# A change to a kernel

A Trainium2 kernel in Tile for eight cores. Each change is traced through the code before it is run; then its result is given, and at the end why.

## The inputs

From the reference program:

~~~python
D_MODEL = 1024
BATCH = 1
SEQ = 512
DEPTH = 1
MIX = D_MODEL // 2
GM_CHUNK = 128
GM_GROUPS = 4
GM_GW = MIX // GM_GROUPS
CONV_WIDTH = 4
LRU_BLOCKS = 8
LRU_BW = MIX // LRU_BLOCKS
LRU_C = 8.0
N_HEADS = 8
HEAD_DIM = MIX // N_HEADS
N_KV = 2
HPG = N_HEADS // N_KV
CMP_LEN = 32
CMP_STRIDE = 16
SLC_LEN = 64
SLC_TOPN = 8
WIN = 512
Q_BLOCK = 128
NSA_Q = N_HEADS * HEAD_DIM
NSA_KV = N_KV * HEAD_DIM
POOL_WINDOWS = (2, 4, 8, 16)
POOL_GROUPS = len(POOL_WINDOWS)
POOL_GW = MIX // POOL_GROUPS
N_BRANCH = 4
N_GROUPS = 4
EXPERTS_PER_GROUP = 4
N_EXPERTS = N_GROUPS * EXPERTS_PER_GROUP
EXPERT_TOPK = 2
D_EXPERT = D_MODEL // 2
EPS = 1e-6
NEG_INF = -1e30
FORCE_SCORE = 1e6
IN_SPLITS = (MIX, MIX, MIX, MIX, NSA_Q, 6 * NSA_KV, 3 * N_HEADS, MIX, N_BRANCH * D_MODEL)
N_IN = sum(IN_SPLITS)
kernel_name = 'hybrid_gated_mixers_hier_moe'
_gather_bg = jax.vmap(jax.vmap(_gather_blocks))
~~~

The reference program's inputs, by name, type and shape, before any split over the cores:

~~~text
x: bfloat16 [1, 512, 1024]
norm1_g: bfloat16 [1, 1024]
w_in: bfloat16 [1, 1024, 7960]
gm_norm_g: bfloat16 [1, 512]
gm_ws: bfloat16 [1, 4, 128, 128]
gm_b: bfloat16 [1, 4, 128]
conv_w: bfloat16 [1, 4, 512]
conv_b: bfloat16 [1, 512]
lru_wa: bfloat16 [1, 8, 64, 64]
lru_ba: bfloat16 [1, 512]
lru_wx: bfloat16 [1, 8, 64, 64]
lru_bx: bfloat16 [1, 512]
lru_lambda: bfloat16 [1, 512]
cmp_pe: bfloat16 [1, 2, 32, 64]
cmp_w1: bfloat16 [1, 2, 2, 2048, 64]
cmp_w2: bfloat16 [1, 2, 2, 64, 64]
pool_w: bfloat16 [1, 4, 128, 128]
pool_scale: bfloat16 [1, 512]
w_branch: bfloat16 [1, 4, 512, 1024]
w_out: bfloat16 [1, 1024, 1024]
norm2_g: bfloat16 [1, 1024]
router_w_group: bfloat16 [1, 1024, 4]
router_b_group: bfloat16 [1, 4]
router_w_expert: bfloat16 [1, 1024, 16]
router_b_expert: bfloat16 [1, 16]
moe_w_gate: bfloat16 [1, 16, 1024, 512]
moe_w_up: bfloat16 [1, 16, 1024, 512]
moe_w_down: bfloat16 [1, 16, 512, 1024]
final_norm_g: bfloat16 [1024]
~~~

## The kernel

This version passes the check below.

~~~python
import ml_dtypes
import numpy as np
import concourse.bass as bass
from concourse import mybir
BF = mybir.dt.bfloat16
F16 = mybir.dt.float16
F32 = mybir.dt.float32
ACT = mybir.ActivationFunctionType
ALU = mybir.AluOpType
X = mybir.AxisListType.X
ALL = ("core_a", "core_b", "hbm")
QUAD = ("core_a", "core_b")
GROUPS = [list(range(8))]
EPS = 1e-6
NEG = -1e30
OFF = 1000.0
def input_shard_spec():
    return {
        "x": (None, ALL, None),
        "gm_norm_g": (None, ALL),
        "gm_ws": (None, QUAD, None, None),
        "gm_b": (None, QUAD, None),
        "conv_w": (None, None, ALL),
        "conv_b": (None, ALL),
        "lru_wa": (None, ALL, None, None),
        "lru_ba": (None, ALL),
        "lru_wx": (None, ALL, None, None),
        "lru_bx": (None, ALL),
        "lru_lambda": (None, ALL),
        "cmp_w1": (None, None, "core_a", None, None),
        "cmp_w2": (None, None, "core_a", None, None),
        "pool_w": (None, QUAD, None, "hbm"),
        "pool_scale": (None, ALL),
        "w_branch": (None, None, None, ALL),
    }
def const_tables():
    i = np.arange(128)
    eye = (i[:, None] == i[None, :]).astype(np.float32)
    diag = np.where(i[None, :] <= i[:, None], 0.0, NEG)
    t = (np.arange(4)[None, :, None] * 128 + i[:, None, None])
    n = np.arange(32)[None, None, :]
    cmask = np.where((16 * n + 31 <= t) & (n < 31), 0.0, NEG).reshape(128, 128)
    before = (i[:, None] < i[None, :]).astype(np.float32)
    upto = (i[:, None] <= i[None, :]).astype(np.float32)
    cb = np.concatenate([eye, diag, cmask, before, np.ones((128, 128)), upto], 1)
    iota = np.broadcast_to(i[None, :] - OFF, (128, 128))
    ch = np.concatenate([eye, iota], 1)
    pair = (i[:, None] % 64 == i[None, :] % 64).astype(np.float32)
    valid = (t[:, :, 0] >= 31).astype(np.float32)
    quad = (i[:, None] // 4 == i[None, :] // 4).astype(np.float32)
    cf = np.concatenate([pair, valid, quad], 1)
    pools = []
    for w in (2, 4, 8, 16):
        s, tt = i[:, None], i[None, :]
        inside = (s <= tt) & (s > tt - w)
        first = inside / np.minimum(tt + 1, w) - eye
        later = inside / w - eye
        corner = (s - 128 > tt - w) / w
        pools.append(np.concatenate([first, later, corner], 1))
    return (
        cb.astype(ml_dtypes.bfloat16),
        ch.astype(np.float16),
        cf.astype(np.float32),
        np.stack(pools).astype(np.float16),
    )
def kernel(tc, ins, outs):
    nc = tc.nc
    V, A, P, G, S = nc.vector, nc.scalar, nc.tensor, nc.gpsimd, nc.sync
    ins = {k: v[:] for k, v in ins.items()}
    out = outs[0]
    tb, th, tf, tp = const_tables()
    t_cb = nc.inline_tensor(tb, name="const_bf16")
    t_ch = nc.inline_tensor(th, name="const_f16")
    t_cf = nc.inline_tensor(tf, name="const_f32")
    t_cp = nc.inline_tensor(tp, name="const_pool")
    ET = mybir.EngineType
    SYNC = mybir.DependencyInfo(mybir.DependencyClass.Sync, mybir.DependencyReason.DATA)
    with (
        tc.manual_schedule(engines={ET.PE, ET.Activation, ET.DVE, ET.Pool, ET.SP}),
        tc.sbuf_pool(name="sb", bufs=1) as sb,
    ):
        def st(name, shape, dt, tag=None):
            return sb.tile(shape, dt, name=name, tag=tag or name)
        pending, issued = [], []
        def queue(dst, src):
            pending.append((dst, src))
        def pump(n, after=None, depth=800):
            for _ in range(min(n, len(pending))):
                dst, src = pending.pop(0)
                size = 1
                for d in dst.shape:
                    size *= d
                d = S.dma_start(out=dst, in_=src)
                if after is not None:
                    tc.add_manual_dep(d.ins, after.ins.name, SYNC, reason="pace the weight loads")
                ahead = size / 512
                for kb, prev in reversed(issued):
                    ahead += kb
                    if ahead > depth:
                        tc.add_manual_dep(d.ins, prev.ins.name, SYNC, reason="pace the weight loads")
                        break
                issued.append((size / 512, d))
        psp = tc.psum_pool(name="ps", bufs=1)
        psp_pool = psp.__enter__()
        def pt_(tag, shape, dt=F32):
            return psp_pool.tile(shape, dt, name="ps" + tag, tag=tag, bufs={"s": 4, "t": 1, "o": 1, "b": 2}[tag])
        x_sb = st("x_sb", [128, 512], BF)
        for h in range(2):
            S.dma_start(out=x_sb[64 * h : 64 * h + 64], in_=ins["x"][0, :, 512 * h : 512 * h + 512])
        pid = S.partition_id()
        cb = st("cb", [128, 768], BF)
        ch = st("ch", [128, 256], F16)
        cf = st("cf", [128, 260], F32)
        idb, dmask, cmask = cb[:, 0:128], cb[:, 128:256], cb[:, 256:384]
        before, ones, upto = cb[:, 384:512], cb[:, 512:640], cb[:, 640:768]
        idh, iota = ch[:, 0:128], ch[:, 128:256]
        pair, valid, quad = cf[:, 0:128], cf[:, 128:132], cf[:, 132:260]
        perm = st("perm", [128, 2, 2, 128], F32)
        hc = st("hc", [128, 5], F32)
        V.memset(hc[:, 0:1], -0.5)
        V.memset(hc[:, 1:2], EPS)
        V.memset(hc[:, 2:4], 1.0)
        V.memset(hc[:, 4:5], EPS / 256)
        nhalf, epsc, epsu = hc[:, 0:1], hc[:, 1:2], hc[:, 4:5]
        A.activation(out=hc[:, 3:4], in_=hc[:, 2:3], func=ACT.Sqrt)
        A.dma_start(out=cf[:], in_=t_cf[:, :])
        def gain(name, src, eng):
            g = st(name, [128, 512], BF)
            for h in range(2):
                eng.dma_start(
                    out=g[64 * h : 64 * h + 64], in_=src[:, 512 * h : 512 * h + 512].to_broadcast([64, 512])
                )
            return g
        g1 = gain("g1", ins["norm1_g"], A)
        A.dma_start(out=ch[:], in_=t_ch[:, :])
        hi = slice(64, 128)
        rec = st("rec", [128, 515], F16)
        hid = st("hid", [128, 32], F16)
        vcD = st("vcD", [128, 4, 64], F16)
        prm = st("prm", [10, 128], BF)
        G.memset(rec[hi, 0:3], 0.0)
        G.memset(hid[:, 31:32], 0.0)
        G.memset(prm[:], 0.0)
        G.memset(vcD[:], 0.0)
        G.memset(perm[:], 0.0)
        w1 = st("w1", [128, 32, 128], BF)
        V.memset(w1[0:64, :, 64:128], 0.0)
        V.memset(w1[64:128, :, 0:64], 0.0)
        win = ins["w_in"][0].rearrange("(k p) n -> p k n", p=128)
        wT = st("wT", [128, 8, 4, 2, 64], BF)
        wM = st("wM", [128, 8, 324], BF)
        wmg = st("wmg", [128, 8, 4, 128], BF)
        kvg = S.snap((pid // 4) * 64)
        c64 = S.snap(pid * 64)
        c128 = S.snap(pid * 128)
        def wload(dst, base, var, n):
            queue(dst, win[:, :, bass.ds(var + base, n)])
        wload(wT[:, :, 1, 0], 2048, c64, 64)
        wload(wT[:, :, 1, 1], 1536, c64, 64)
        wload(wT[:, :, 2, 0], 2560 + 256, kvg, 64)
        wload(wT[:, :, 2, 1], 2560 + 512, kvg, 64)
        pump(4, depth=9999)
        queue(cb[:], t_cb[:, :])
        pump(1, depth=9999)
        per = st("per", [32, 2, 64], BF)
        ws = st("ws", [128, 128], BF)
        wax = st("wax", [128, 2, 64], BF)
        wload(wM[:, :, 0:64], 2560 + 384, kvg, 64)
        wload(wM[:, :, 64:128], 2560 + 640, kvg, 64)
        wload(wM[:, :, 128:192], 512, c64, 64)
        wload(wM[:, :, 192:320], 3352, S.snap((pid // 2) * 128), 128)
        wload(wM[:, :, 320:323], 3328, S.snap(pid * 3), 3)
        queue(wax[hi, 0], ins["lru_wa"][0, 0])
        queue(wax[hi, 1], ins["lru_wx"][0, 0])
        queue(ws[:], ins["gm_ws"][0, 0])
        queue(per[:], ins["cmp_pe"][0].rearrange("c l d -> l c d"))
        wload(wT[:, :, 3, 0], 2560, kvg, 64)
        wload(wT[:, :, 3, 1], 2560 + 128, kvg, 64)
        for c in range(2):
            queue(w1[64 * c : 64 * c + 64, :, 64 * c : 64 * c + 64], ins["cmp_w1"][0, c, 0].rearrange("(l d) e -> d l e", d=64))
        w2 = st("w2", [128, 64], BF)
        queue(w2[:], ins["cmp_w2"][0].rearrange("c g e d -> (c g e) d"))
        wload(wT[:, :, 0, 0], 0, c64, 64)
        wload(wT[:, :, 0, 1], 1024, c64, 64)
        pband = st("pband", [128, 384], F16)
        queue(pband[:], t_cp[bass.ds(S.snap(pid // 2), 1)].rearrange("o p f -> (o p) f"))
        pw = st("pw", [128, 64], BF)
        queue(pw[:], ins["pool_w"][0, 0])
        gb = st("gb", [64, 128], BF)
        queue(gb[:], ins["gm_b"][0].to_broadcast([64, 128]))
        for n in (3, 1, 0, 2):
            wload(wmg[:, :, n], 3864 + 1024 * n, c128, 128)
        wb = st("wb", [128, 4, 4, 128], BF)
        for n in (3, 1, 0, 2):
            queue(wb[:, n], ins["w_branch"][0, n].rearrange("(p q) d -> p q d", q=4))
        n_mix = len(pending)
        wo = st("wo", [128, 8, 1024], BF)
        wov = ins["w_out"][0].rearrange("(k p) d -> p k d", p=128)
        for k in range(8):
            queue(wo[:, k : k + 1], wov[:, k : k + 1])
        n_out = len(pending) - n_mix
        g2 = st("g2", [128, 512], BF)
        g3 = st("g3", [128, 256], BF)
        for h in range(2):
            queue(g2[64 * h : 64 * h + 64], ins["norm2_g"][:, 512 * h : 512 * h + 512].to_broadcast([64, 512]))
        for c in range(4):
            queue(g3[c:128:4], ins["final_norm_g"].unsqueeze(0)[:, 256 * c : 256 * c + 256].to_broadcast([32, 256]))
        wr = st("wr", [128, 8, 20], BF)
        queue(wr[:, :, 0:4], ins["router_w_group"][0].rearrange("(k p) g -> p k g", p=128))
        queue(wr[:, :, 4:20], ins["router_w_expert"][0].rearrange("(k p) g -> p k g", p=128))
        br = st("br", [64, 20], BF)
        queue(br[:, 0:4], ins["router_b_group"].to_broadcast([64, 4]))
        queue(br[:, 4:20], ins["router_b_expert"].to_broadcast([64, 16]))
        n_small = len(pending) - n_mix - n_out
        wg = st("wg", [128, 2, 8, 512], BF)
        wu = st("wu", [128, 2, 8, 512], BF)
        wd = st("wd", [128, 2, 4, 1024], BF)
        e0, e1 = S.snap(pid * 2), S.snap(pid * 2 + 1)
        ev = [bass.ds(e0, 1), bass.ds(e1, 1)]
        for e in range(2):
            for w, nm in ((wg, "moe_w_gate"), (wu, "moe_w_up")):
                v = ins[nm][0, ev[e]].rearrange("o (k p) f -> p (o k) f", p=128)
                for k in range(0, 8, 2):
                    queue(w[:, e, k : k + 2], v[:, k : k + 2])
        for e in range(2):
            v = ins["moe_w_down"][0, ev[e]].rearrange("o (k p) f -> p (o k) f", p=128)
            for k in range(4):
                queue(wd[:, e, k : k + 1], v[:, k : k + 1])
        def rms(srcs, tag, tot, scale=1.0, hidden=None, up=1.0, pairs=pair):
            sq = st("sq" + tag, [128, 512], F32, "sq")
            ss = st("ss" + tag, [128, len(srcs)], F32)
            w = srcs[0].shape[1]
            for j, src in enumerate(srcs):
                A.activation(
                    out=sq[:, w * j : w * j + w], in_=src, func=ACT.Square, scale=scale, accum_out=ss[:, j : j + 1]
                )
            for j in range(len(srcs)):
                P.matmul(tot[:], pairs, ss[:, j : j + 1], start=j == 0, stop=j == len(srcs) - 1)
            if hidden:
                hidden()
            rs = st("rs" + tag, [128, 2], F32)
            A.activation(out=rs[:, 0:1], in_=tot[:], func=ACT.Sqrt, scale=1.0 / 1024 / up**2, bias=epsc if up == 1.0 else epsu)
            V.reciprocal(rs[:, 1:2], rs[:, 0:1])
            return rs[:, 1:2]
        hn = st("hn", [128, 512], F16)
        rs1 = rms([x_sb[:]], "1", pt_("s", [128, 1]))
        V.scalar_tensor_tensor(hn[:], x_sb[:], rs1, g1[:], ALU.mult, ALU.mult)
        hp = pt_("s", [128, 4, 128], F16)
        for k in range(4):
            P.transpose(hp[:, k], hn[:, 128 * k : 128 * k + 128], idh)
        hT = st("hT", [128, 8, 64], F16)
        for j, nm in enumerate(("conv_b", "lru_ba", "lru_bx", "lru_lambda")):
            A.dma_start(out=prm[4 + j : 5 + j, 64:128], in_=ins[nm])
        A.dma_start(out=prm[0:4, 64:128], in_=ins["conv_w"][0])
        A.dma_start(out=prm[8:9, 0:64], in_=ins["gm_norm_g"])
        A.dma_start(out=prm[9:10, 0:64], in_=ins["pool_scale"])
        A.activation(out=hc[:, 3:4], in_=hc[:, 2:3], func=ACT.Softplus)
        ready = V.tensor_copy(
            out=hT[:].rearrange("p (h k) t -> p k h t", h=2), in_=hp[:].rearrange("p k (h t) -> p k h t", h=2)
        )
        H = st("H", [128, 8, 8, 64], F16)
        with tc.collective(replica_groups=GROUPS, shared_outs=[H[:]], sems=2) as cc:
            incs = [
                cc.remote_dma_broadcast_einops(
                    H[:, 4 * j : 4 * j + 4], hT[:, 4 * j : 4 * j + 4], remote_sem=cc.sems[j],
                    repeat="R p k f -> S p k R f",
                )
                for j in range(2)
            ]
            for j in range(2):
                cc.wait_inc(cc.sems[j], incs[j], acquire=[H[:, 4 * j : 4 * j + 4]])
        Hk = [H[:, k].rearrange("p r t -> p (r t)") for k in range(8)]
        warm = pt_("t", [128, 256])
        for k in range(14):
            P.matmul(warm[:], idh, ch[:], start=True, stop=True)
        pump(n_mix, after=ready)
        def proj(j, p=None, ks=range(8)):
            p = p or pt_("b", [128, 512])
            for k in ks:
                P.matmul(p[:], wT[:, k, j].rearrange("p a b -> p (a b)"), Hk[k], start=k == 0, stop=k == 7)
            return p
        pB = proj(1, ks=range(4))
        pC = proj(2, ks=range(4))
        proj(1, pB, range(4, 8))
        qT = st("qT", [128, 512], F16)
        A.mul(qT[0:64], pB[0:64], 0.125)
        V.tensor_copy(out=qT[64:128], in_=qT[0:64])
        A.copy(out=rec[hi, 3:515], in_=pB[hi])
        prp = pt_("s", [128, 10], BF)
        P.transpose(prp[:], prm[:], idb[0:10, 0:10])
        lf = st("lf", [128, 10], F32)
        V.tensor_copy(out=lf[:], in_=prp[:])
        lb = st("lb", [128, 5], F32)
        V.tensor_scalar(lb[hi, 0:2], lf[hi, 5:7], 0.5, None, ALU.mult)
        A.activation(out=lb[hi, 2:3], in_=lf[hi, 7:8], func=ACT.Softplus, scale=-1.0)
        cw = st("cw", [128, 4, 64], BF)
        V.tensor_tensor(
            cw[hi], idb[hi, 64:128].unsqueeze(1).to_broadcast([64, 4, 64]),
            lf[hi, 0:4].unsqueeze(2).to_broadcast([64, 4, 64]), ALU.mult,
        )
        V.tensor_scalar(lb[hi, 3:4], lb[hi, 2:3], -4.0, None, ALU.mult)
        V.tensor_scalar(lb[hi, 4:5], lb[hi, 2:3], 4.0, None, ALU.mult)
        gmn, psc = lf[0:64, 8:9], lf[0:64, 9:10]
        A.activation(out=hc[:, 3:4], in_=hc[:, 2:3], func=ACT.Exp)
        proj(2, pC, range(4, 8))
        kT = st("kT", [128, 512], F16)
        V.tensor_copy(out=kT[:], in_=pC[:])
        yT = pt_("o", [64, 512])
        nmx = st("nmx", [128, 4, 2], F32)
        rsum = st("rsum", [128, 4, 3], F32)
        coef = st("coef", [128, 4, 3], F32)
        gt = st("gt", [128, 4, 3], F32)
        M = st("M", [128, 4, 324], F16)
        sS, pr, pT = {}, {}, {}
        def scores(i):
            n = 128 * (i + 1)
            sS[i] = [pt_("s", [128, 512]) for a in range(2)]
            for a in range(2):
                lo = slice(64 * a, 64 * a + 64)
                P.matmul(
                    sS[i][a][:, 0:n], qT[lo, 128 * i : n], kT[lo, 0:n], start=True, stop=False, skip_group_check=True
                )
            for a in range(2):
                P.matmul(sS[i][a][:, n - 128 : n], idb, dmask, start=False, stop=True, skip_group_check=True)
            for a in range(2):
                V.tensor_reduce(nmx[:, i, a : a + 1], sS[i][a][:, 0:n], X, ALU.max, negate=True)
        def expo(i):
            n = 128 * (i + 1)
            pr[i] = [sb.tile([128, 512], F16, name="pr%d" % a, bufs=2) for a in range(2)]
            for a in range(2):
                A.activation(
                    out=pr[i][a][:, 0:n], in_=sS[i][a][:, 0:n], func=ACT.Exp, bias=nmx[:, i, a : a + 1],
                    accum_out=rsum[:, i, 1 + a : 2 + a],
                )
        def gates(i):
            A.activation(out=gt[:, i], in_=M[:, i, 320:323], func=ACT.Tanh, scale=0.5)
        def weigh(i):
            n = 128 * (i + 1)
            V.reciprocal(coef[:, i, 1:3], rsum[:, i, 1:3])
            V.scalar_tensor_tensor(coef[:, i, 1:3], gt[:, i, 1:3], 1.0, coef[:, i, 1:3], ALU.add, ALU.mult)
            for a in range(2):
                V.tensor_scalar(pr[i][a][:, 0:n], pr[i][a][:, 0:n], coef[:, i, 1 + a : 2 + a], None, ALU.mult)
        def flip(i, eng):
            tp = pt_("t", [128, 2, 4, 128], F16)
            for a in range(2):
                for j in range(i + 1):
                    P.transpose(tp[:, a, j], pr[i][a][:, 128 * j : 128 * j + 128], idh)
            pT[i] = sb.tile([128, 2, 4, 128], F16, name="pT", bufs=2)
            (A.copy if eng is A else V.tensor_copy)(out=pT[i][:, :, 0 : i + 1], in_=tp[:, :, 0 : i + 1])
        P.matmul(yT[:], vcD[:, 0], Hk[0], start=True, stop=False, skip_group_check=True)
        def pv(i):
            for a in range(2):
                for j in range(i + 1):
                    P.matmul(
                        yT[:, 128 * i : 128 * i + 128], M[:, j, 64 * a : 64 * a + 64], pT[i][:, a, j],
                        start=False, stop=False, skip_group_check=True,
                    )
        def tokens(i, eng):
            p = pt_("b", [128, 324])
            for k in range(8):
                P.matmul(p[:, 0:323], Hk[k][:, 128 * i : 128 * i + 128], wM[:, k, 0:323], start=k == 0, stop=k == 7)
            (A.copy if eng is A else V.tensor_copy)(out=M[:, i, 0:323], in_=p[:, 0:323])
        tg = [st("tg%d" % n, [128, 512], F16) for n in range(4)]
        gate_ps = {}
        def branch_gate(n, tag="b", act=True):
            p = pt_(tag, [128, 512])
            for k in range(8):
                P.matmul(p[:], wmg[:, k, n], Hk[k], start=k == 0, stop=k == 7)
            gate_ps[n] = p
            if act:
                gate_tanh(n)
        def gate_tanh(n):
            A.activation(out=tg[n][:], in_=gate_ps[n][:], func=ACT.Tanh, scale=0.5)
        xcp = pt_("b", [128, 512])
        for k in range(4):
            P.matmul(xcp[hi], cw[hi, k], rec[hi, k : k + 512], start=k == 0, stop=k == 3)
        xc = st("xc", [128, 512], F16)
        A.activation(out=xc[hi], in_=xcp[hi], func=ACT.Identity, bias=lf[hi, 4:5])
        scores(0)
        scores(1)
        expo(0)
        tokens(0, V)
        expo(1)
        rp, ip = pt_("b", [128, 512]), pt_("b", [128, 512])
        P.matmul(rp[hi], wax[hi, 0], xc[hi], start=True, stop=True)
        P.matmul(ip[hi], wax[hi, 1], xc[hi], start=True, stop=True)
        tr, ti = st("tr", [128, 512], F32), st("ti", [128, 512], F32)
        A.activation(out=tr[hi], in_=rp[hi], func=ACT.Tanh, bias=lb[hi, 0:1], scale=0.5)
        A.activation(out=ti[hi], in_=ip[hi], func=ACT.Tanh, bias=lb[hi, 1:2], scale=0.5)
        gates(0)
        weigh(0)
        scores(2)
        tokens(1, V)
        flip(0, V)
        expo(2)
        gates(1)
        weigh(1)
        la, lt = st("la", [128, 512], F32), st("lt", [128, 512], F32)
        A.activation(out=la[hi], in_=tr[hi], func=ACT.Exp, bias=lb[hi, 3:4], scale=lb[hi, 3:4])
        A.activation(out=lt[hi], in_=tr[hi], func=ACT.Tanh, bias=lb[hi, 4:5], scale=lb[hi, 4:5])
        a2 = st("a2", [128, 512], F32)
        G.tensor_tensor(a2[hi], la[hi], la[hi], ALU.mult)
        G.tensor_tensor(a2[hi], a2[hi], lt[hi], ALU.mult)
        G.tensor_tensor(a2[hi], a2[hi], lt[hi], ALU.add)
        scores(3)
        tokens(2, V)
        pv(0)
        flip(1, V)
        V.scalar_tensor_tensor(ti[hi], ti[hi], 1.0, xc[hi], ALU.add, ALU.mult)
        gates(2)
        weigh(2)
        expo(3)
        pD = proj(3)
        kc = st("kc", [128, 2, 32, 16], F16)
        pDv = pD[:].rearrange("p (n l) -> p n l", l=16)
        A.copy(out=kc[:, 0, 0:31], in_=pDv[:, 0:31])
        V.tensor_copy(out=kc[:, 1, 0:31], in_=pDv[:, 1:32])
        pv(1)
        flip(2, V)
        wsp = pt_("s", [128, 128], BF)
        P.transpose(wsp[:], ws[:], idb)
        wsT = st("wsT", [128, 128], BF)
        pep = pt_("s", [128, 32], BF)
        P.transpose(pep[:], per[:].rearrange("l c d -> l (c d)"), idb[0:32, 0:32])
        V.tensor_copy(out=kc[:, :, 31], in_=pep[:].rearrange("p (j l) -> p j l", j=2))
        V.tensor_tensor(wsT[:], wsp[:], upto, ALU.mult)
        for x in range(2):
            for c in range(2):
                V.tensor_copy(
                    out=perm[:, x, c].rearrange("k (t h c) -> k h t c", h=2, c=2)[:, :, :, c],
                    in_=idh.rearrange("k (h x t) -> k h x t", h=2, x=2)[:, :, x],
                )
        tokens(3, V)
        pv(2)
        A.activation(out=a2[hi], in_=a2[hi], func=ACT.Sqrt)
        hq = pt_("s", [128, 512])
        for l in range(32):
            P.matmul(hq[:, 0:32], w1[:, l], kc[:, l // 16, :, l % 16], start=l == 0, stop=l == 31)
        pA = proj(0)
        hb = st("hb", [128, 1], F32)
        V.tensor_copy(out=hb[:], in_=hq[:, 31:32])
        A.activation(out=hid[:, 0:31], in_=hq[:, 0:31], func=ACT.Gelu_apprx_tanh, bias=hb[:])
        gates(3)
        weigh(3)
        vg = st("vg", [128, 4, 64], F16)
        A.activation(out=vg[:], in_=M[:, :, 128:192], func=ACT.Gelu_apprx_tanh)
        flip(3, V)
        pdp = pt_("b", [128, 512])
        for i in range(4):
            sl = slice(128 * i, 128 * i + 128)
            xd = M[:, i, 192:320]
            P.matmul(pdp[:, sl], xd, pband[:, 0:128] if i == 0 else pband[:, 128:256], start=True, stop=i == 0)
            if i:
                P.matmul(pdp[:, sl], M[:, i - 1, 192:320], pband[:, 256:384], start=False, stop=True)
        kcp = pt_("s", [128, 512])
        P.matmul(kcp[0:64, 0:32], w2[0:64], hid[0:64], start=True, stop=True)
        kcT = st("kcT", [64, 32], F16)
        hid4 = st("hid4", [128, 4, 32], F16)
        V.tensor_copy(out=hid4[64:128], in_=hid[64:128].unsqueeze(1).to_broadcast([64, 4, 32]))
        V.tensor_copy(out=kcT[:], in_=kcp[0:64, 0:32])
        branch_gate(3, act=False)
        vcp = pt_("s", [128, 64])
        P.matmul(vcp[:], hid4[64:128].rearrange("p a b -> p (a b)"), w2[64:128], start=True, stop=True)
        vsq = st("vsq", [128, 4, 64], F32)
        vss = st("vss", [128, 4], F32)
        V.tensor_tensor(vsq[:], vg[:], vg[:], ALU.mult)
        V.tensor_reduce(vss[:], vsq[:], X, ALU.add)
        vsa = st("vsa", [128, 8, 4], F32)
        vr = st("vr", [128, 4], F32)
        with tc.collective(replica_groups=GROUPS, shared_outs=[vsa[:]], sems=1) as cc:
            inc = cc.remote_dma_broadcast_einops(vsa[:], vss[:], remote_sem=cc.sems[0], repeat="R p f -> S p R f")
            cc.wait_inc(cc.sems[0], inc, acquire=[vsa[:]])
        V.scalar_tensor_tensor(ti[hi], a2[hi], 0.5, ti[hi], ALU.mult, ALU.mult)
        pd = st("pd", [128, 512], F16)
        V.tensor_copy(out=pd[:], in_=pdp[:])
        ug = st("ug", [128, 512], F16)
        A.activation(out=ug[:], in_=pA[:], func=ACT.Gelu_apprx_tanh)
        scp = pt_("s", [128, 4, 32])
        P.matmul(scp[:].rearrange("p i n -> p (i n)"), idb, cmask, start=True, stop=False, skip_group_check=True)
        for i in range(4):
            P.matmul(
                scp[:, i], qT[0:64, 128 * i : 128 * i + 128], kcT[:], start=False, stop=i == 3, skip_group_check=True
            )
        pv(3)
        cmx = st("cmx", [128, 4], F32)
        V.tensor_reduce(cmx[:], scp[:], X, ALU.max)
        csb = st("csb", [128, 4, 32], F32)
        V.tensor_tensor(csb[:], scp[:], cmx[:].unsqueeze(2).to_broadcast([128, 4, 32]), ALU.subtract)
        ydp = pt_("s", [64, 512])
        P.matmul(ydp[:], pw[:], pd[:], start=True, stop=True)
        yd = st("yd", [64, 512], F16)
        cpr = st("cpr", [128, 4, 32], F16)
        A.activation(out=cpr[:], in_=csb[:], func=ACT.Exp)
        gate_tanh(3)
        A.mul(yd[:], ydp[:], psc)
        branch_gate(1)
        branch_gate(2, "s")
        hs = st("hs", [128, 512], F32)
        V.tensor_tensor_scan(hs[hi], la[hi], ti[hi], 0.0, ALU.mult, ALU.add)
        for i in range(4):
            V.tensor_copy(out=vcD[32 * i : 32 * i + 32, i], in_=vcp[32 * i : 32 * i + 32])
        V.tensor_reduce(vr[:], vsa[:].rearrange("p r i -> p i r"), X, ALU.add)
        V.tensor_scalar(vr[:], vr[:], 1.0 / 512, EPS, ALU.mult, ALU.add)
        G.tensor_tensor(vr[:], vr[:], nhalf.to_broadcast([128, 4]), ALU.pow)
        yab = st("yab", [128, 512], F16)
        V.tensor_tensor(yab[hi], ug[hi], hs[hi], ALU.mult)
        V.tensor_reduce(rsum[:, :, 0], cpr[:], X, ALU.add)
        V.reciprocal(coef[:, :, 0], rsum[:, :, 0])
        V.scalar_tensor_tensor(coef[:, :, 0], gt[:, :, 0], 1.0, coef[:, :, 0], ALU.add, ALU.mult)
        V.tensor_tensor(coef[:, :, 0], coef[:, :, 0], valid, ALU.mult)
        V.tensor_tensor(cpr[:], cpr[:], coef[:, :, 0:1].to_broadcast([128, 4, 32]), ALU.mult)
        vn = st("vn", [128, 4, 64], F16)
        V.tensor_tensor(vn[:], vg[:], vr[:].unsqueeze(2).to_broadcast([128, 4, 64]), ALU.mult)
        cptp = pt_("s", [128, 128], F16)
        P.transpose(cptp[:], cpr[:].rearrange("p i n -> p (i n)"), idh)
        cpt = st("cpt", [128, 128], F16)
        V.tensor_copy(out=cpt[:], in_=cptp[:])
        for i in range(4):
            P.matmul(
                yT[:, 128 * i : 128 * i + 128], vcD[:, i], cpt[:], start=False, stop=True, skip_group_check=True
            )
        yc = st("yc", [64, 512], F16)
        V.tensor_scalar(yc[:], yT[:], 0.5, None, ALU.mult)
        acc = st("acc", [128, 512], F32)
        mrg = st("mrg", [128, 8, 64], F16)
        last = []
        def branch(n, tag, first=False, final=False):
            p = pt_(tag, [128, 512])
            for q in range(4):
                P.matmul(p[:], wb[:, n, q], Y[n][:, q], start=q == 0, stop=q == 3)
            if first:
                V.scalar_tensor_tensor(acc[:], tg[n][:], 1.0, p[:], ALU.add, ALU.mult)
            else:
                prod = sb.tile([128, 512], F32, name="prod", bufs=2)
                V.scalar_tensor_tensor(prod[:], tg[n][:], 1.0, p[:], ALU.add, ALU.mult)
                dst = mrg[:].rearrange("p s t -> p (s t)") if final else acc[:]
                last.append(V.tensor_tensor(dst, acc[:], prod[:], ALU.add))
        pump(n_out + n_small)
        pump(3)
        Y = [st("Y%d" % n, [128, 4, 512], F16) for n in range(4)]
        with tc.collective(replica_groups=GROUPS, shared_outs=[y[:] for y in Y], sems=4) as cc:
            incs = {}
            def send_y(n, src):
                incs[n] = cc.remote_dma_broadcast_einops(
                    Y[n][:], src, remote_sem=cc.sems[n], repeat="R (p q) f -> S (R p) q f", sizes=dict(q=4)
                )
            send_y(3, yd[:])
            send_y(1, yab[hi])
            send_y(2, yc[:])
            mxp = pt_("s", [64, 512])
            for i in range(4):
                P.matmul(mxp[:, 128 * i : 128 * i + 128], vn[:, i], wsT[:], start=True, stop=True)
            mx = st("mx", [64, 4, 128], F32)
            V.scalar_tensor_tensor(
                mx[:], mxp[:].rearrange("p (i t) -> p i t", i=4), gmn,
                gb[:].unsqueeze(1).to_broadcast([64, 4, 128]), ALU.mult, ALU.add,
            )
            mixed = V.tensor_tensor(yab[0:64], mx[:].rearrange("p i t -> p (i t)"), ug[0:64], ALU.mult)
            send_y(0, yab[0:64])
            for n in (3, 1, 2, 0):
                cc.wait_inc(cc.sems[n], incs[n], acquire=[Y[n][:]])
        pump(5, after=mixed)
        branch(3, "b", first=True)
        branch(1, "b")
        branch_gate(0, "s")
        branch(2, "s")
        branch(0, "b", final=True)
        A.activation(out=hc[:, 3:4], in_=hc[:, 2:3], func=ACT.Sqrt)
        psp.__exit__(None, None, None)
        psp = tc.psum_pool(name="ps2", bufs=1, reuse_waits="tile")
        psp_pool = psp.__enter__()
        def ps(shape, dt=F32, tag="b"):
            return psp_pool.tile(shape, dt, name="ps" + tag, tag=tag, bufs={"b": 6, "m": 2}[tag])
        def keep_warm(n):
            w = ps([128, 256])
            for _ in range(n):
                P.matmul(w[:], idh, ch[:], start=True, stop=True)
        MT = st("MT", [128, 8, 64], F16)
        with tc.collective(replica_groups=GROUPS, shared_outs=[MT[:]], sems=1) as cc:
            inc = cc.remote_dma_broadcast_einops(MT[:], mrg[:], remote_sem=cc.sems[0], rearrange="R p S f -> S p R f")
            cc.wait_inc(cc.sems[0], inc, acquire=[MT[:]])
        keep_warm(14)
        po = ps([128, 512])
        for h in range(2):
            r = slice(64 * h, 64 * h + 64)
            for rep in range(2):
                P.matmul(po[r], idb[r, r], x_sb[r], start=rep == 0, stop=False, skip_group_check=True)
        for k in range(8):
            for h in range(2):
                P.matmul(
                    po[64 * h : 64 * h + 64], MT[:, k], wo[:, k, 512 * h : 512 * h + 512],
                    start=False, stop=k == 7, skip_group_check=True,
                )
        pump(4, after=last[-1])
        hg = st("hg", [128, 512], F16)
        rs2 = rms([po[:]], "2", ps([128, 1]), 0.5, hidden=lambda: V.scalar_tensor_tensor(hg[:], po[:], 0.5 / 16, g2[:], ALU.mult, ALU.mult), up=16.0)
        h2 = st("h2", [128, 512], F32, "a2")
        A.mul(h2[:], po[:], 0.5)
        A.activation(out=hc[:, 3:4], in_=hc[:, 2:3], func=ACT.Exp)
        tn = st("tn", [128, 512], F16)
        V.tensor_scalar(tn[:], hg[:], rs2, None, ALU.mult)
        T = st("T", [128, 4, 2, 512], F16, "wmg")
        C = st("C", [128, 4, 2], F32)
        taken = st("taken", [128, 4, 16], BF)
        with tc.collective(replica_groups=GROUPS, shared_outs=[T[:], C[:], taken[:]], sems=3) as cc:
            inc = 0
            for h in range(2):
                inc += cc.remote_dma_broadcast_einops(
                    T[:, :, h], tn[64 * h : 64 * h + 64], remote_sem=cc.sems[0],
                    repeat="R (q p) f -> S (R p) q f", sizes=dict(q=4),
                )
            ttp = ps([128, 4, 128], F16)
            for k in range(4):
                P.transpose(ttp[:, k], hg[:, 128 * k : 128 * k + 128], idh)
            tt = st("tt", [128, 4, 2, 64], F16)
            V.tensor_copy(out=tt[:].rearrange("p k h t -> p (k h t)"), in_=ttp[:].rearrange("p k t -> p (k t)"))
            lgp = ps([64, 20])
            for k in range(8):
                P.matmul(lgp[:], tt[:, k % 4, k // 4], wr[:, k], start=k == 0, stop=k == 7)
            lg = st("lg", [64, 20], F32)
            V.scalar_tensor_tensor(lg[:], lgp[:], rs2[0:64], br[:], ALU.mult, ALU.add)
            r1 = st("r1", [64, 8], F32)
            V.tensor_reduce(r1[:, 0:1], lg[:, 0:4], X, ALU.max, negate=True)
            eg = st("eg", [64, 4], F32)
            A.activation(out=eg[:], in_=lg[:, 0:4], func=ACT.Exp, bias=r1[:, 0:1], accum_out=r1[:, 2:3])
            ngm = st("ngm", [64, 4], F32)
            V.tensor_scalar(ngm[:], lg[:, 0:4], r1[:, 0:1], 0.0, ALU.add, ALU.not_equal)
            em = st("em", [64, 16], F32)
            V.scalar_tensor_tensor(
                em[:].rearrange("p (g e) -> p g e", g=4), ngm[:].unsqueeze(2).to_broadcast([64, 4, 4]), NEG,
                lg[:, 4:20].rearrange("p (g e) -> p g e", g=4), ALU.mult, ALU.add,
            )
            top = st("top", [64, 8], F32)
            V.max(top[:], em[:])
            A.activation(out=r1[:, 4:5], in_=top[:, 0:1], func=ACT.Exp, scale=-1.0, bias=top[:, 1:2])
            cmb = st("cmb", [64, 16], F32)
            cm2 = st("cm2", [64, 16], F32)
            V.tensor_scalar(cmb[:], em[:], top[:, 0:1], None, ALU.is_equal)
            V.tensor_scalar(r1[:, 5:6], r1[:, 4:5], 1.0, r1[:, 2:3], ALU.add, ALU.mult)
            V.tensor_scalar(cm2[:], em[:], top[:, 1:2], r1[:, 4:5], ALU.is_equal, ALU.mult)
            V.reciprocal(r1[:, 6:7], r1[:, 5:6])
            V.tensor_tensor(cmb[:], cmb[:], cm2[:], ALU.add)
            gone = V.tensor_scalar(cmb[:], cmb[:], r1[:, 6:7], None, ALU.mult)
            inc2 = cc.remote_dma_broadcast_einops(
                C[:], cmb[:], remote_sem=cc.sems[1], rearrange="R (q p) (S e) -> S (R p) q e", sizes=dict(q=4, e=2)
            )
            picks = st("picks", [64, 16], BF)
            V.tensor_scalar(picks[:], cmb[:], 0.0, None, ALU.is_gt)
            inc3 = cc.remote_dma_broadcast_einops(
                taken[:], picks[:], remote_sem=cc.sems[2], repeat="R (q p) e -> S (R p) q e", sizes=dict(q=4)
            )
            cc.wait_inc(cc.sems[0], inc, acquire=[T[:]])
            cc.wait_inc(cc.sems[1], inc2, acquire=[C[:]])
            cc.wait_inc(cc.sems[2], inc3, acquire=[taken[:]])
        pump(99, after=gone)
        sums = [ps([128, 256], tag="m") for x in range(2)]
        def to_quarters(src, start, xc):
            for x, c in xc:
                P.matmul(
                    sums[x][:], perm[:, x, c], src[:, 256 * c : 256 * c + 256],
                    start=start and c == 0, stop=False, skip_group_check=True,
                )
        to_quarters(h2, True, [(0, 0), (0, 1), (1, 0)])
        msk = st("msk", [128, 4, 2], BF)
        V.tensor_scalar(msk[:], C[:], 0.0, None, ALU.is_gt)
        cw16 = st("cw16", [128, 4, 2], F16)
        pos = ps([128, 4, 2])
        P.matmul(
            pos[:].rearrange("p q e -> p (q e)"), before, msk[:].rearrange("p q e -> p (q e)"),
            start=True, stop=False, skip_group_check=True,
        )
        for j in range(3):
            P.matmul(
                pos[:, j + 1 : 4], ones, msk[:, j : j + 1].to_broadcast([128, 3 - j, 2]),
                start=False, stop=j == 2, skip_group_check=True,
            )
        to_quarters(h2, True, [(1, 1)])
        pm = st("pm", [128, 4, 2], F16)
        V.scalar_tensor_tensor(pm[:], msk[:], -OFF, pos[:], ALU.mult, ALU.add)
        sel = st("sel", [128, 4, 2, 128], F16, "la")
        for q in range(4):
            V.tensor_tensor(
                sel[:, q], iota.unsqueeze(1).to_broadcast([128, 2, 128]),
                pm[:, q].unsqueeze(2).to_broadcast([128, 2, 128]), ALU.is_equal,
            )
        V.tensor_copy(out=cw16[:], in_=C[:])
        XT = st("XT", [128, 8, 2, 128], F16, "Y0")
        first = [ps([128, 256]) for k in range(4)]
        for q in range(4):
            for k in range(4):
                P.matmul(
                    first[k][:], T[:, q, 0, 128 * k : 128 * k + 128], sel[:, q].rearrange("p e s -> p (e s)"),
                    start=q == 0, stop=q == 3,
                )
        for k in range(4):
            (V.tensor_copy if k % 2 else A.copy)(out=XT[:, k].rearrange("p e s -> p (e s)"), in_=first[k][:])
        for k2 in range(2, 4):
            p = ps([128, 2, 256])
            for kk in range(2):
                k = 2 * k2 + kk
                for q in range(4):
                    P.matmul(
                        p[:, kk], T[:, q, k // 4, 128 * (k % 4) : 128 * (k % 4) + 128],
                        sel[:, q].rearrange("p e s -> p (e s)"), start=q == 0, stop=q == 3,
                    )
            (V.tensor_copy if k2 % 2 else A.copy)(
                out=XT[:, 2 * k2 : 2 * k2 + 2].rearrange("p k e s -> p k (e s)"), in_=p[:]
            )
        selT = st("selT", [128, 2, 4, 128], F16, "tr")
        wsl = st("wsl", [128, 2], F32)
        wsp2 = ps([128, 2])
        for e in range(2):
            p = ps([128, 4, 128], F16)
            for q in range(4):
                P.transpose(p[:, q], sel[:, q, e], idh)
                P.matmul(wsp2[:, e : e + 1], sel[:, q, e], cw16[:, q, e : e + 1], start=q == 0, stop=q == 3)
            (V.tensor_copy if e else A.copy)(out=selT[:, e], in_=p[:])
        V.tensor_scalar(wsl[:], wsp2[:], 0.5, None, ALU.mult)
        cntp = ps([1, 16])
        for q in range(4):
            P.matmul(cntp[:], ones[:, 0:1], taken[:, q], start=q == 0, stop=q == 3)
        cnt = st("cnt", [1, 1], mybir.dt.int32)
        V.tensor_reduce(cnt[:], cntp[:], X, ALU.max)
        hd = st("hd", [128, 2, 4, 128], BF, "lt")
        o = st("o", [128, 2, 2, 512], BF, "Y1")
        for e in range(2):
            pg, pu = ps([128, 4, 128]), ps([128, 4, 128])
            for f in range(4):
                for k in range(8):
                    P.matmul(pg[:, f], wg[:, e, k, 128 * f : 128 * f + 128], XT[:, k, e], start=k == 0, stop=k == 7)
            for f in range(4):
                for k in range(8):
                    P.matmul(pu[:, f], wu[:, e, k, 128 * f : 128 * f + 128], XT[:, k, e], start=k == 0, stop=k == 7)
            sg = sb.tile([128, 4, 128], F32, name="sg", bufs=2)
            A.activation(out=sg[:], in_=pg[:], func=ACT.Tanh, scale=0.5)
            V.scalar_tensor_tensor(sg[:], sg[:], 1.0, pg[:], ALU.add, ALU.mult)
            V.tensor_tensor(hd[:, e], sg[:], pu[:], ALU.mult)
        for h in range(2):
            for e in range(2):
                p = ps([128, 512])
                for f in range(4):
                    P.matmul(p[:], hd[:, e, f], wd[:, e, f, 512 * h : 512 * h + 512], start=f == 0, stop=f == 3)
                if e:
                    V.tensor_scalar(o[:, e, h], p[:], wsl[:, e : e + 1], None, ALU.mult)
                else:
                    A.mul(o[:, e, h], p[:], wsl[:, e : e + 1])
        def overflow():
            full = ps([128, 4, 16])
            P.matmul(
                full[:].rearrange("p q e -> p (q e)"), before, taken[:].rearrange("p q e -> p (q e)"),
                start=True, stop=False, skip_group_check=True,
            )
            for j in range(3):
                P.matmul(
                    full[:, j + 1 : 4], ones, taken[:, j : j + 1].to_broadcast([128, 3 - j, 16]),
                    start=False, stop=j == 2, skip_group_check=True,
                )
            late = st("late", [128, 4, 16], BF)
            V.tensor_scalar(late[:], full[:], 128.0, None, ALU.is_ge)
            S.dma_start(out=lated[:, :], in_=late[:].rearrange("p q e -> p (q e)"))
            mine = st("mine", [64, 16], BF)
            S.dma_start(
                out=mine[:], in_=lated[bass.ds(S.snap(pid * 16), 16), :].rearrange("p (q e) -> q p e", q=4)
            )
            V.scalar_tensor_tensor(cmb[:], cmb[:], 0.5, mine[:], ALU.mult, ALU.mult)
            tnp = ps([128, 4, 128], F16)
            for k in range(4):
                P.transpose(tnp[:, k], tn[:, 128 * k : 128 * k + 128], idh)
            V.tensor_copy(out=tt[:].rearrange("p k h t -> p k (h t)"), in_=tnp[:])
            ex = st("ex", [128, 512], F32, "tg2")
            V.memset(ex[:], 0.0)
            with tc.For_i(0, 16, 1) as e:
                for w, nm in ((wg, "moe_w_gate"), (wu, "moe_w_up"), (wd, "moe_w_down")):
                    S.dma_start(out=w[:, 0], in_=ins[nm][0, bass.ds(e, 1)].rearrange("o (k p) f -> p (o k) f", p=128))
                pg, pu = ps([64, 512]), ps([64, 512])
                for p, w in ((pg, wg), (pu, wu)):
                    for k in range(8):
                        P.matmul(p[:], tt[:, k % 4, k // 4], w[:, 0, k], start=k == 0, stop=k == 7)
                sg = st("sgo", [64, 512], F32, "sq")
                A.activation(out=sg[:], in_=pg[:], func=ACT.Tanh, scale=0.5)
                V.scalar_tensor_tensor(sg[:], sg[:], 1.0, pg[:], ALU.add, ALU.mult)
                V.tensor_tensor(sg[:], sg[:], pu[:], ALU.mult)
                ho = st("ho", [64, 512], BF, "tg0")
                V.tensor_scalar(ho[:], sg[:], cmb[:, 0:1], None, ALU.mult)
                V.tensor_copy(out=cm2[:, 0:15], in_=cmb[:, 1:16])
                V.tensor_copy(out=cmb[:, 0:15], in_=cm2[:, 0:15])
                hop = ps([128, 4, 64], BF)
                for f in range(4):
                    P.transpose(hop[:, f], ho[:, 128 * f : 128 * f + 128], idb[0:64, 0:64])
                hoT = st("hoT", [128, 4, 64], BF, "tg1")
                V.tensor_copy(out=hoT[:], in_=hop[:])
                p = ps([128, 512])
                for h in range(2):
                    for f in range(4):
                        P.matmul(
                            p[64 * h : 64 * h + 64], hoT[:, f], wd[:, 0, f, 512 * h : 512 * h + 512],
                            start=f == 0, stop=f == 3, skip_group_check=True,
                        )
                V.tensor_tensor(ex[:], ex[:], p[:], ALU.add)
            to_quarters(ex, False, [(0, 0), (0, 1), (1, 0), (1, 1)])
        lated = nc.dram_tensor("lated", [128, 64], BF)
        most = nc.values_load(cnt[0:1, 0:1], min_val=0, max_val=512)
        O = st("O", [128, 2, 8, 256], BF, "H")
        op = [st("op%d" % x, [128, 2, 4, 256], BF, "Y%d" % (2 + x)) for x in range(2)]
        fg = st("fg", [128, 2, 256], BF)
        F = st("F", [128, 2, 8, 256], BF, "wT")
        with tc.collective(replica_groups=GROUPS, shared_outs=[O[:], F[:]], sems=4) as cc:
            inco, incf = [], []
            for x in range(2):
                for h in range(2):
                    for q in range(2):
                        p = ps([128, 2, 256])
                        for e in range(2):
                            P.matmul(
                                p[:].rearrange("p c f -> p (c f)"), selT[:, e, 2 * x + q], o[:, e, h],
                                start=e == 0, stop=e == 1,
                            )
                        if x and h and q:
                            A.copy(out=op[x][:, q, 2], in_=p[:, 0])
                            V.tensor_copy(out=op[x][:, q, 3], in_=p[:, 1])
                        else:
                            (V.tensor_copy if q else A.copy)(out=op[x][:, q, 2 * h : 2 * h + 2], in_=p[:])
                inco.append(
                    sum(
                        cc.remote_dma_broadcast_einops(
                            O[64 * q : 64 * q + 64, x], op[x][:, q], remote_sem=cc.sems[x],
                            rearrange="R (S p) c f -> S (p c) R f",
                        )
                        for q in range(2)
                    )
                )
            with tc.If(most > 128):
                overflow()
            A.activation(out=hc[:, 3:4], in_=hc[:, 2:3], func=ACT.Sqrt)
            for x in range(2):
                cc.wait_inc(cc.sems[x], inco[x], acquire=[O[:, x]])
                for r in range(8):
                    P.matmul(sums[x][:], idb, O[:, x, r], start=False, stop=r == 7, skip_group_check=True)
                rs3 = rms([sums[x][:]], "3%d" % x, ps([128, 1]), pairs=quad)
                V.scalar_tensor_tensor(fg[:, x], sums[x][:], rs3, g3[:], ALU.mult, ALU.mult)
                incf.append(
                    cc.remote_dma_broadcast_einops(
                        F[:, x], fg[:, x], remote_sem=cc.sems[2 + x], repeat="R p f -> S p R f",
                    )
                )
            for x in range(2):
                cc.wait_inc(cc.sems[2 + x], incf[x], acquire=[F[:, x]])
        ov = out[0].rearrange("(r x t) (c f) -> x (t c) r f", x=2, t=32, c=4)
        for x in range(2):
            S.dma_start(out=ov[x], in_=F[:, x])
        psp.__exit__(None, None, None)
~~~

## The check

Each version is built for the chip and then run in the instruction-level simulator with its race detector on. The run must end, and the outputs must be finite and agree with the reference within bounds. A version can fail by a data race, a semaphore race, a deadlock, NaN or inf, wrong values, a read of memory that it has not written, or a refusal by the build. The simulator fills memory that was never written with NaN and refuses most reads of bytes that still belong to an earlier tile. Tile gives a tile its slot at its first write; tiles of one tag take their slots in the order in which the code first writes them, while other ready work may be reordered; a deadlock over slots is found when the kernel is built. The race detector takes semaphore waits and drains, with what follows from them, as order. Queue order serves between TensorE's matmuls and transposes, except in the row-tile case below; on another engine it does not order a compute instruction's write after an earlier compute instruction's read, whatever the distance. It also counts as data races, when nothing orders them, two engines on one PSUM bank and 32-partition quadrant, reads included; two matmuls from different row tiles of one tiling mode into one bank and quadrant; and two Pool instructions in which different Q7 cores both read or both write the same 16 partitions, the cores being counted from each operand's start partition. A wait on an engine's compute instruction covers its earlier compute instructions. Most reads of SBUF or PSUM bytes last written under another tensor's name are refused, padding included.

## Change 1, to the kernel above

~~~diff
--- before.py
+++ after.py
@@ -2,6 +2,7 @@
 import numpy as np
 import concourse.bass as bass
 from concourse import mybir
+from concourse.libnrt import PhysicalAddress, get_dma_mask_from_physical, logical_to_physical_core_id
 BF = mybir.dt.bfloat16
 F16 = mybir.dt.float16
 F32 = mybir.dt.float32
@@ -660,7 +661,8 @@
                     sums[x][:], perm[:, x, c], src[:, 256 * c : 256 * c + 256],
                     start=start and c == 0, stop=False, skip_group_check=True,
                 )
-        to_quarters(h2, True, [(0, 0), (0, 1), (1, 0)])
+        to_quarters(h2, True, [(0, 0), (0, 1), (1, 0), (1, 1)])
+        keep_warm(1)
         msk = st("msk", [128, 4, 2], BF)
         V.tensor_scalar(msk[:], C[:], 0.0, None, ALU.is_gt)
         cw16 = st("cw16", [128, 4, 2], F16)
@@ -674,7 +676,7 @@
                 pos[:, j + 1 : 4], ones, msk[:, j : j + 1].to_broadcast([128, 3 - j, 2]),
                 start=False, stop=j == 2, skip_group_check=True,
             )
-        to_quarters(h2, True, [(1, 1)])
+        keep_warm(3)
         pm = st("pm", [128, 4, 2], F16)
         V.scalar_tensor_tensor(pm[:], msk[:], -OFF, pos[:], ALU.mult, ALU.add)
         sel = st("sel", [128, 4, 2, 128], F16, "la")
@@ -805,7 +807,7 @@
         fg = st("fg", [128, 2, 256], BF)
         F = st("F", [128, 2, 8, 256], BF, "wT")
         with tc.collective(replica_groups=GROUPS, shared_outs=[O[:], F[:]], sems=4) as cc:
-            inco, incf = [], []
+            inco = []
             for x in range(2):
                 for h in range(2):
                     for q in range(2):
@@ -838,13 +840,19 @@
                     P.matmul(sums[x][:], idb, O[:, x, r], start=False, stop=r == 7, skip_group_check=True)
                 rs3 = rms([sums[x][:]], "3%d" % x, ps([128, 1]), pairs=quad)
                 V.scalar_tensor_tensor(fg[:, x], sums[x][:], rs3, g3[:], ALU.mult, ALU.mult)
-                incf.append(
-                    cc.remote_dma_broadcast_einops(
-                        F[:, x], fg[:, x], remote_sem=cc.sems[2 + x], repeat="R p f -> S p R f",
+            for arm in tc.SwitchCoreId([ET.Pool]):
+                rank = arm.logical % 8
+                chip = [logical_to_physical_core_id(arm.logical - rank + r, arm.node_id_4) for r in range(8)]
+                root = PhysicalAddress.from_phys(chip[0], node_id=arm.node_id_4)
+                for x in range(2):
+                    cc.remote_dma(
+                        F[:, x, rank], fg[:, x], remote_sem=cc.sems[2 + x], pid=root.pnc, routing_id=root.rid,
+                        dma_engine_mask=get_dma_mask_from_physical(chip[rank], chip[0]),
                     )
-                )
-            for x in range(2):
-                cc.wait_inc(cc.sems[2 + x], incf[x], acquire=[F[:, x]])
+                if rank == 0:
+                    inc = sum(get_dma_mask_from_physical(c, chip[0]).bit_count() for c in chip)
+                    for x in range(2):
+                        cc.wait_inc(cc.sems[2 + x], inc, acquire=[F[:, x]])
         ov = out[0].rearrange("(r x t) (c f) -> x (t c) r f", x=2, t=32, c=4)
         for x in range(2):
             S.dma_start(out=ov[x], in_=F[:, x])
~~~

### Trace

1. The diff, in order.
 - Hunk 1 imports three helpers: `PhysicalAddress`, `get_dma_mask_from_physical` and `logical_to_physical_core_id`.
 - Hunk 2 moves the `(1, 1)` call of `to_quarters` ahead of `pos` and adds `keep_warm(1)`, one PSUM tile of tag `b`.
 - Hunk 3 puts `keep_warm(3)` where `(1, 1)` was, one more tile of tag `b`.
 - Hunk 4 drops `incf`.
 - Hunk 5 replaces the final broadcast into `F` and the two waits on `cc.sems[2 + x]`. A per-core switch on Pool now sends each rank's `fg[:, x]` to the root alone, and the waits sit under `if rank == 0:`. The two output DMAs after it are unchanged.

2. Moved matmul. Does `(1, 1)` still accumulate onto the right start? The calls run (0,0), (0,1), (1,0), (1,1), with `start=start and c == 0` giving True, False, True, False. For `sums[1]` the c=0 matmul starts the group and c=1 adds, both in one bank and on all 128 rows. The Trainium skill's page on the PSUM buffer says that a matmul without `first_mm` adds where the bit is set, and `(1, 0)` has just set it. The operand `h2` is written by `A.mul(h2[:], po[:], 0.5)` well before, and both earlier calls already need all of it. The move changes no data.

3. `keep_warm` tiles. Each call does `w = ps([128, 256])`, 1024 bytes in a 2 KiB bank, and writes it n times with `start=True`. The operands are `idh` and `ch[:]`, loaded at the beginning. The `sums` tiles use tag `m`, so no open accumulation shares a bank with `w`.

4. Can the two new `b` tiles starve the six slots? Before them, tag `b` holds `w` of the earlier warm-up, `po`, the rms total, `ttp` and `lgp`, then the new `w`, `pos` and another `w`. The new tiles have no reader, so each is released once its own matmuls are done. `po` is last read by `A.mul(h2[:]...)` and `hg`, `ttp` by `tt`, `lgp` by `lg`; all those readers come earlier in the code and depend on nothing after them. `pos` is read by `pm`, a Vector instruction that waits only on the `pos` matmuls and `msk`. The following `first` tiles take four slots and are copied out before the loop over `k2`. No cycle forms through the two insertions.

5. The sends. In each arm, `rank = arm.logical % 8`, and `chip` lists eight physical cores from the same base. Rank 0 sends `fg[:, 0]` to `F[:, 0, 0]`, rank 3 to `F[:, 0, 3]`, rank 7 to `F[:, 0, 7]`, each `[128, 256]` on both sides. Together the eight fill `F[:, x]` at the root, whose shape is `[128, 8, 256]`. The old layout `"R p f -> S p R f"` puts sender R at the same index, so the root's layout agrees.

6. The count. A sender uses the mask `get_dma_mask_from_physical(chip[rank], chip[0])`. The root waits for the sum of `bit_count()` over all eight masks, itself included. Is one increment per set bit correct? The two expressions match in form. The body of `cc.remote_dma` is left out, so the unit of its increment is not settled here. Semaphores 2 and 3 each carry one `x`, so neither wait can be filled by the other half's arrivals.

7. Source `fg`. `V.scalar_tensor_tensor(fg[:, x], ...)` writes it on Vector before the switch. The sends are traced afterwards and name `fg[:, x]` as source, so the dependency is visible to Tile. Both halves are now sent after the second `rms`, which costs time only.

8. Waits removed. Formerly every core ran `cc.wait_inc(cc.sems[2 + x], incf[x], acquire=[F[:, x]])` for x = 0 and 1. Now rank 0 alone runs it. What do the other seven cores have in `F`?

9. Take rank 1. Its arm sends `fg[:, 0]` and `fg[:, 1]` with `pid=root.pnc, routing_id=root.rid`, so the bytes land in core 0's SBUF. No sender names rank 1 as a destination. The arm contains no wait, and no other instruction writes `F`: the only uses are its `st(...)` line, `shared_outs`, the arms and the output DMAs.

10. Which bytes does `F` occupy there? `F = st("F", [128, 2, 8, 256], BF, "wT")` shares the one slot of tag `wT`. Its size is 2·8·256·2 = 8192 bytes per partition, and `wT` is 8·4·2·64·2 = 8192 bytes. The slot was last written under the name `wT` by the eight `wload` calls on it, all real weights.

11. Is the read limited to rank 0? The lines after the collective are `for x in range(2):` and `S.dma_start(out=ov[x], in_=F[:, x])`. They are outside the `for arm` loop and outside `if rank == 0:`, so every core runs them. On ranks 1 to 7 the DMA reads 4096 bytes per partition per `x`, last written as `wT`. The check refuses most reads of bytes last written under another tensor's name.

12. Could `shared_outs=[O[:], F[:]]` count as a write? It declares `F` to the collective and may give it its slot, which would let the build succeed. It moves no bytes into ranks 1 to 7. How the collective marks ownership in the simulator is not printed, and neither is whether outputs of ranks other than 0 are compared.

13. If that read were let through, ranks 1 to 7 would store finite weight values in `out`, a wrong result wherever those outputs are compared. On rank 0 the acquire of `F[:, x]` comes before the DMA, so its output is sound.

14. Weighing. The warm-up edits and the moved matmul are harmless, and the root's gather is consistent in shape and count. The unguarded output DMA on seven cores reads a slot never written under the name `F`, on every schedule. A refused read is met before any comparison of values. The forecast is a stale-tile read, with some chance of a pass if the collective marks `F` as owned and only rank 0's output counts.

Verdict before the run: it reads memory that it has not written, or goes out of bounds (chance of passing: 30 in 100).

### Result

The version read memory that it had not written, or went out of bounds.

~~~text
concourse.bass_interp.WorkerFailure: Worker process crashed during simulation: 2 (exit code 1), 3 (exit code 1), 4 (exit code 1), 5 (exit code 1), 6 (exit code 1), 7 (exit code 1), 8 (exit code 1)
Worker 2 raised RuntimeError: Attempt to read data for sbuf tensor F_1146 (id: 142) accessed memory that's potentially conflicting with
- wT_134 (line 84, id: 18)
(The other workers' errors are in this exception's `raised`, and on stderr.)
~~~

## Trying a fix

Steps 9 to 11 found this fault: workers 2 to 8 are ranks 1 to 7, whose `F_1146` still holds `wT_134` when the unguarded output DMA reads it. The repair puts that DMA into the root's arm, on Pool, the engine that the switch covers.

~~~diff
--- before.py
+++ after.py
@@ -852,8 +852,7 @@
                 if rank == 0:
                     inc = sum(get_dma_mask_from_physical(c, chip[0]).bit_count() for c in chip)
+                    ov = out[0].rearrange("(r x t) (c f) -> x (t c) r f", x=2, t=32, c=4)
                     for x in range(2):
                         cc.wait_inc(cc.sems[2 + x], inc, acquire=[F[:, x]])
-        ov = out[0].rearrange("(r x t) (c f) -> x (t c) r f", x=2, t=32, c=4)
-        for x in range(2):
-            S.dma_start(out=ov[x], in_=F[:, x])
+                        G.dma_start(out=ov[x], in_=F[:, x])
         psp.__exit__(None, None, None)
~~~

Only the root reads `F` now, and each read waits in its own arm for the count announced on `cc.sems[2 + x]`. Ranks 1 to 7 send and store nothing, so no stale `wT` bytes are read. The main risk is a comparison of `out` on every rank, which would find it unwritten on seven cores. The unit of the `remote_dma` increment is a smaller risk, since the first fault could have hidden a wrong count. A pass is somewhat more likely than not. Chance of passing: 66 in 100.

The patched version passed the check.

The patch cures the fault: ranks 1 to 7 no longer read `F`, and the root's waits and data are kept. The run confirms the root's count and that stores from the other cores are not needed by the check; it was not run on a chip. The output DMAs move from SP to Pool, behind the root's own sends. The try took workers 2 to 8 for ranks 1 to 7, which is likely but not printed. No hunk was tested alone.

## Why change 1 failed

The rule that decides is the check's: most reads of bytes last written under another tensor's name are refused, this DMA's read among them. Before the change, `repeat="R p f -> S p R f"` wrote `F` on every core, so the unguarded output DMA was sound. A wait cannot replace that: it moves no data, and neither does `shared_outs`. On a chip the seven cores would likely store old weights into their own `out` (not run).

The trace in hindsight. The forecast before the run was right, and steps 9 to 11 decided it. Their counts hold: 8192 bytes per partition for each tensor, eight `wload` calls, 4096 bytes per `x`.

Step 2 is false in "both earlier calls already need all of it": the matmuls of three pairs precede that of `(1, 1)`, each reading 256 of the 512 columns of `h2`; `(0, 1)` already reads the half that `(1, 1)` reads. The conclusion stands.

Steps 6 and 12 rested on left-out lines. The first result settles that `shared_outs` does not mark `F` as written. The patched version, which stores from the root's arm alone, shows that the check accepts the root's count and needs no store elsewhere. Step 13's stored weights were not run.

To carry over. When a broadcast to every core becomes a gather to one root, list every later read of the destination and check that it runs only on the root, or on a core where something else has last written those bytes under the destination's own name; a wait or `shared_outs` entry puts no data on the other cores.
